# A change to a kernel

A Trainium2 kernel in Tile. Each change is traced through the code before it is run; then its result is given, and at the end why.

## The inputs

From the reference program:

~~~python
D_MODEL = 2048
BATCH = 1
SEQ = 512
DEPTH = 2
CHUNK = 64
N_META = 16
D_A = D_MODEL // 2
CONV_WIDTH = 31
H_B = 8
DH_B = D_MODEL // (2 * H_B)
D_C = D_MODEL // 8
H_IDX = 16
D_IDX = 64
TOPK_MAX = 256
Q_BLOCK = 128
N_BUCKETS = 32
MAX_DISTANCE = 128
D_MIX_EVEN = D_A + H_B * DH_B
EVEN_SPLITS = (D_A, D_A, D_A, H_B * DH_B, D_C, H_B * DH_B, H_IDX * D_IDX, D_IDX, H_IDX)
P_EVEN = sum(EVEN_SPLITS)
H_C = 16
DK_C = D_MODEL // H_C
DV_C = D_MODEL // H_C
D_REC = H_C * DK_C
N_EVEN = (DEPTH + 1) // 2
N_ODD = DEPTH // 2
RMS_EPS = 1e-6
LN_EPS = 1e-5
NEG_INF = -1e30
kernel_name = 'chunk_causal_hybrid_conv_dsa_hgrn2'
_drawn_inputs = setup_inputs
def setup_inputs(seed: int = 0) -> dict:
    key = jax.random.key(seed)
    ks = jax.random.split(key, 20)
    nrm = lambda k, shape, s: jax.random.normal(k, shape, jnp.float32) * s
    return {
        'x': nrm(ks[0], (BATCH, SEQ, D_MODEL), 1.0),
        'meta_tokens': nrm(ks[1], (N_META, D_MODEL), 1.0),
        'norm_gain': 1.0 + nrm(ks[2], (DEPTH, D_MODEL), 0.02),
        'final_norm_gain': 1.0 + nrm(ks[3], (D_MODEL,), 0.02),
        'rel_bias_table': nrm(ks[4], (N_BUCKETS, H_B), 0.5),
        'w_in_even': nrm(ks[5], (N_EVEN, D_MODEL, P_EVEN), D_MODEL ** -0.5),
        'conv_w': nrm(ks[6], (N_EVEN, CONV_WIDTH, D_A), CONV_WIDTH ** -0.5),
        'conv_b': nrm(ks[7], (N_EVEN, D_A), 0.01),
        'conv_ln_gain': 1.0 + nrm(ks[8], (N_EVEN, D_A), 0.02),
        'conv_ln_bias': nrm(ks[9], (N_EVEN, D_A), 0.01),
        'kv_norm_gain': 1.0 + nrm(ks[10], (N_EVEN, D_C), 0.02),
        'w_uk': nrm(ks[11], (N_EVEN, H_B, D_C, DH_B), D_C ** -0.5),
        'w_uv': nrm(ks[12], (N_EVEN, H_B, D_C, DH_B), D_C ** -0.5),
        'w_out_even': nrm(ks[13], (N_EVEN, D_MIX_EVEN, D_MODEL), D_MIX_EVEN ** -0.5),
        'w_in_odd': nrm(ks[14], (N_ODD, D_MODEL, 4 * D_REC), D_MODEL ** -0.5),
        'lb_logits': nrm(ks[15], (DEPTH, D_REC), 0.1),
        'rec_norm_gain': 1.0 + nrm(ks[16], (N_ODD, D_REC), 0.02),
        'w_out_odd': nrm(ks[17], (N_ODD, D_REC, D_MODEL), D_REC ** -0.5),
    }
def setup_inputs(seed=0):
    import zlib
    import numpy as np
    out = dict(_drawn_inputs(seed))
    spreads = {}
    factors = {'norm_gain': 2.893,
     'final_norm_gain': 8.64,
     'conv_b': 8.0,
     'conv_ln_gain': 31.73,
     'conv_ln_bias': 58.231,
     'kv_norm_gain': 8.0,
     'lb_logits': 8.0,
     'rec_norm_gain': 25.773}
    for name, (base, spread) in spreads.items():
        noise = np.random.default_rng([zlib.crc32(name.encode()), seed]).standard_normal(out[name].shape)
        drawn = base * np.exp(spread * noise) if base else spread * noise
        out[name] = __import__('jax').numpy.asarray(drawn.astype(out[name].dtype))
    for name, factor in factors.items():
        out[name] = (out[name] * factor).astype(out[name].dtype)
    return out
~~~

## The kernel

This version passes the check below. Parts that the changes do not touch are left out, as marked.

~~~python
import math
from contextlib import ExitStack
import numpy as np
import concourse.bass as bass
import concourse.bass_isa as bass_isa
import concourse.tile as tile
from concourse import mybir
from concourse._compat import with_exitstack
F32 = mybir.dt.float32
F32R = mybir.dt.float32r
F16 = mybir.dt.float16
U8 = mybir.dt.uint8
I32 = mybir.dt.int32
BF16 = mybir.dt.bfloat16
AF = mybir.ActivationFunctionType
OP = mybir.AluOpType
AX = mybir.AxisListType.X
SEQ = 512
NM = 16
T = SEQ + NM
HT = T // 2
D = 2048
KT = D // 128
HB = 8
NB = 4
TOPK = 128
CW = 31
NEG = -1e30
TAKEN = -3e38
BIG = 3e38
EPS = 1e-6
LN_EPS = 1e-5
BL = 1056
BOFF = 527
LEVELS = (1, 2, 4, 8, 16, 32, 64)
KS, QS = 2.0 ** 14, 1.0
EROLE = {"gt": "em", "gb": "em", "qh": "em", "rstd": "em", "u": "em",
# ... lines 38 to 41 left out
EVEN = "g0 s0 g1 s1 g2 s2 s3 s4 s5 s6 s7 k0 k1 k2 k3 g3 g4 h0 h1 h2 g5 h3 g6 h4 g7 h5 n0 h6 h7".split()
STAGE = ([([128, T], "z", 8)] * 8 + [([128, T], "Kh", 3)] * 3 + [([128, 5, 128], "Vt", 3)] * 3
         + [([128, T], "L", 5)] * 2)
V_G0, V_G1, V_GF = 0, 16, 32
V_CW = 48
V_CB = V_CW + 8 * CW
V_LG = V_CB + 8
V_LB = V_LG + 8
V_KV = V_LB + 8
V_LL0 = V_KV + 2
V_LL1 = V_LL0 + 16
V_RG = V_LL1 + 16
NV = V_RG + 16
S_KW, S_QI, S_C, S_GLU, S_GQ, S_GA = 0, 3, 1, 11, 27, 43
S_OE = 51
S_FQV = 67
S_G = S_FQV + 48
S_OO = S_G + 16
NS = S_OO + 16
@with_exitstack
def trunk_kernel(ctx: ExitStack, tc: tile.TileContext, x: bass.AP, w: bass.AP, wukv: bass.AP,
# ... lines 63 to 65 left out
    V, S, G, P, Q = nc.vector, nc.scalar, nc.gpsimd, nc.tensor, nc.sync
    def band(level):
        return tc.high_priority(level * 1000000)
    WGT, EVAC, SIDE, CONV = 5, 4, 3, 2
    consts = ctx.enter_context(tc.tile_pool(name="consts", bufs=1, side="left"))
    wpool = ctx.enter_context(tc.tile_pool(name="wpool", bufs=3, side="left"))
    main_ps = ctx.enter_context(tc.tile_pool(name="main_ps", bufs=3, space=bass.MemoryType.PSUM))
    side_ps = ctx.enter_context(tc.tile_pool(name="side_ps", bufs=3, space=bass.MemoryType.PSUM))
    dram = ctx.enter_context(tc.tile_pool(name="dram", bufs=1, space=bass.MemoryType.DRAM))
    def cst(shape, dt, name):
        return consts.tile(shape, dt, name=name, bufs=1)
    def ps1():
        return side_ps.tile([128, 512], F32, name="s1", bufs=4)
    def pso():
        return side_ps.tile([128, 512], F32, name="po", bufs=1)
# ... lines 81 to 89 left out
    def ones_of(val, name):
        t = cst([128, 128], F32, name)
        V.memset(t, val)
        return t
# ... lines 94 to 97 left out
    S.activation(ones_h, ones_c, AF.Copy, scale=2.0)
# ... lines 99 to 104 left out
    warm_in = wpool.tile([128, 1024], F16, name="wl", bufs=5)[:, :512]
    V.memset(warm_in, 1.0)
    warm = main_ps.tile([128, 512], F32, name="mps", bufs=3)
# ... lines 108 to 110 left out
    def col(c):
        return vec[:, c:c + 1]
    EXP = float(2 ** 23)
    queued = {}
    def all_sum(out, src, op=None):
        queued["G"] = G.partition_all_reduce(out, src, channels=128, reduce_op=op or bass_isa.ReduceOp.add)
    def half_exponent(u, total):
        V.tensor_scalar(u, total.bitcast(I32), 24, 23, op0=OP.logical_shift_right, op1=OP.logical_shift_left)
    def scale_from(total, name, pool=consts):
        u = pool.tile([128, 1], I32, name=name + "u", bufs=1)
        half_exponent(u, total)
        sc = pool.tile([128, 1], I32, name=name + "s", bufs=1)
        V.tensor_scalar(sc, u, -1.0, 204 * EXP, op0=OP.mult, op1=OP.add)
        back = pool.tile([128, 1], F32, name=name + "b", bufs=1)
        V.tensor_scalar(back, u, 1.0, -27 * EXP, op0=OP.mult, op1=OP.add)
        return sc.bitcast(F32), back
    vmax = cst([128, 8], F32, "vmax")
    vabs = cst([128, 8], F32, "vabs")
    with band(WGT + 1):
        for i, (at, n) in enumerate(((V_G0, 16), (V_G1, 16), (V_LG, 8), (V_LB, 8), (V_KV, 2), (V_RG, 16))):
# ... lines 131 to 133 left out
        V.tensor_tensor(vmax, vmax, vmax, op=OP.mult)
# ... lines 135 to 138 left out
        for i, at in enumerate((V_G0, V_G1)):
            V.tensor_scalar(gains[:, i, :], vec[:, at:at + 16], xscale[i][0], None, op0=OP.mult)
    stat = cst([128, 3, 16], F32, "stat")
# ... lines 142 to 145 left out
    def load_raw(s, pieces=1):
        w32 = wpool.tile([128, 2048], F32, name="w32", bufs=3)
        n = 2048 // pieces
        for i in range(pieces):
            queued["Q"] = Q.dma_start(w32[:, i * n:(i + 1) * n], w[s, :, i * n:(i + 1) * n])
        return w32
    def square_sum(src, ss):
        junk = wpool.tile([128, 2048], BF16, name="junk", bufs=1)
        S.activation(junk[:, :src.shape[-1]], src, AF.Square, accum_out=ss)
    def scales(total, back):
        u = wpool.tile([128, 1], I32, name="u", bufs=4)
        half_exponent(u, total)
        sc = wpool.tile([128, 1], I32, name="sc", bufs=4)
        V.tensor_scalar(sc, u, -1.0, 204 * EXP, op0=OP.mult, op1=OP.add)
        inv = wpool.tile([128, 1], I32, name="inv", bufs=4)
        V.tensor_scalar(inv, u, back, None, op0=OP.add)
        return sc.bitcast(F32), inv.bitcast(F32)
    def split_weights(src, sc):
        hi = wpool.tile([128, 1024], F16, name="wh", bufs=5)
        lo = wpool.tile([128, 1024], F16, name="wl", bufs=5)
        queued["S"] = S.activation(hi, src, AF.Identity, scale=sc)
        V.scalar_tensor_tensor(lo, src, sc, hi, op0=OP.mult, op1=OP.subtract)
        return hi, lo
    def behind(name):
        return tc.issue_after(queued[name].ins) if name in queued else ExitStack()
    def load(s, back, keep=None, known=None, early="S"):
        w32 = load_raw(s)
        if known is None:
            ss = wpool.tile([128, 1], F32, name="ss", bufs=4)
            with behind("S"), behind(early):
                square_sum(w32, ss)
            total = wpool.tile([128, 1], F32, name="tot", bufs=4) if keep is None else keep
            all_sum(total, ss)
            known = scales(total, back)
        sc, inv = known
        halves = [split_weights(w32[:, 1024 * n:1024 * (n + 1)], sc) for n in range(2)]
        return [h[0] for h in halves], [h[1] for h in halves], inv
    flow, clock, tasks = [], [0.0], []
    def at(us, job):
        tasks.append((us, len(tasks), job))
    def catch_up(last=False):
        tasks.sort(key=lambda v: v[:2])
        while tasks and (last or tasks[0][0] < clock[0]):
            us, _, job = tasks.pop(0)
            after = next((i for t, i in flow if t >= us), None)
            with tc.issue_after(after.ins) if after is not None else ExitStack():
                job()
            tasks.sort(key=lambda v: v[:2])
    def bank():
        return main_ps.tile([128, 512], F32, name="mps", bufs=3)
    def columns(wide):
        return (slice(0, HT), slice(HT, T)) if wide else (slice(NM, T),)
    def stripe(s, X, back, wide=True, order=(0, 1), ring=None, keep=None, known=None, early="S"):
        catch_up()
        cols = columns(wide)
        ring = [r or bank for r in ring or (None, None)]
        parts = [(r(), sl) for r, sl in zip(ring, cols)]
        parts = [(p[:, :sl.stop - sl.start], sl) for p, sl in parts]
        with band(WGT), behind("V"):
            hi, lo, inv = load(s, back, keep, known, early)
        queued.pop("V", None)
        for n, half in enumerate(order):
            for o, sl in parts:
                for k in range(8):
                    kt = half * 8 + k
                    xh, xl = X[kt]
                    ws = slice(k * 128, k * 128 + 128)
                    if xh.shape[-1] == SEQ:
                        sl = slice(0, SEQ)
                    P.matmul(o, hi[half][:, ws], xh[:, sl], start=n == 0 and k == 0, stop=False)
                    P.matmul(o, hi[half][:, ws], xl[:, sl], start=False, stop=False)
                    mm = P.matmul(o, lo[half][:, ws], xh[:, sl], start=False, stop=n == 1 and k == 7)
                    clock[0] += 3 * o.shape[-1] / 2350
                    flow.append((clock[0], mm))
        return parts, inv
    def raw_stripes(X, gain, todo):
        jobs = []
        for w32, m, ring in todo:
# ... lines 224 to 236 left out
        return [parts for w32, m, parts in jobs]
    def put(dst, parts, inv):
        o = T - dst.shape[-1]
        for p, sl in parts:
            S.activation(dst[:, sl.start - o:sl.stop - o], p[:dst.shape[0]], AF.Identity, scale=inv)
    def evac(dst, parts, rstd):
        o = T - dst.shape[-1]
        for p, sl in parts:
            V.tensor_tensor(dst[:, sl.start - o:sl.stop - o], p[:dst.shape[0]], rstd[:dst.shape[0], sl],
                            op=OP.mult)
    def split_rounded(pool, src):
        xh = pool.tile([128, T], F32R, name="ch", bufs=2)
        xl = pool.tile([128, T], F32R, name="cl", bufs=2)
        S.activation(xh, src, AF.Identity)
        V.tensor_tensor(xl, src, xh.bitcast(F32), op=OP.subtract)
        return xh, xl
    def split(pair, src, scale):
        xh, xl = pair[:, 0, :], pair[:, 1, :]
        queued["A"] = S.activation(xh, src, AF.Identity, scale=scale)
        V.scalar_tensor_tensor(xl, src, scale, xh, op0=OP.mult, op1=OP.subtract)
        return xh, xl
    def mean_bcast(ones, src, tmp, n=T, ring=(None, None)):
        pieces = []
        step = HT if n == T else n
        for o in range(0, n, step):
            p = (ring[len(pieces)] or ps1)()
            for j, s in enumerate(src):
                P.matmul(p[:, :step], ones, s[:, o:o + step], start=j == 0, stop=j == len(src) - 1)
            pieces.append((p[:, :step], slice(o, o + step)))
        return pieces
    def rstd_from(pieces, dst, eps, tmp=None):
        for p, sl in pieces:
            S.activation(dst[:, sl], p, AF.Ln, bias=eps)
            done = S.activation(dst[:, sl], dst[:, sl], AF.Exp, scale=-0.5)
            if tmp is not None:
                t = tmp[:, sl]
                S.activation(t, dst[:, sl], AF.Square)
                V.scalar_tensor_tensor(t, p, eps, t, op0=OP.add, op1=OP.mult)
                S.activation(t, t, AF.Identity, scale=-0.5, bias=c15)
                V.tensor_tensor(dst[:, sl], dst[:, sl], t, op=OP.mult)
        return done
    bdram = dram.tile([HB, 16, BL], F32, name="bdram")
    mbd = dram.tile([HB, 128, T], F32, name="mbd")
    h1d = dram.tile([KT, 128, T], F32, name="h1d")
    osum = [[dram.tile([128, 1024], F32, name=f"os{p}{i}") for i in range(4)] for p in range(7)]
    esum = [[dram.tile([128, 1024], F32, name=f"es{p}{i}") for i in range(4)] for p in range(8)]
    def sum_steps(sa, sb, d, first=0):
        k1, k2 = slice(first, first + 1024), slice(1024 - first, 2048 - first)
        a1, a2, b1, b2 = w[sa, :, k1], w[sa, :, k2], w[sb, :, k1], w[sb, :, k2]
        return [[(d[0], b1, 0), (d[2], a1, 0)], [(d[0], b2, 1), (d[2], b1, 1)], [(d[1], d[0], 0)],
                [(d[1], a1, 1)], [(d[3], d[1], 0)], [(d[3], a2, 1)]]
    def waves(first, sums, at=0):
        steps = [sum_steps(first + 2 * p, first + 2 * p + 1, d, at) for p, d in enumerate(sums)]
        return [t for h in range(len(sums) + 5) for p in range(len(sums)) if 0 <= h - p < 6 for t in steps[p][h - p]]
    def send(todo, n, name="G"):
        with band(CONV), behind(name):
            for _ in range(min(n, len(todo))):
                dst, src, add = todo.pop(0)
                G.dma_start(dst, src, accum_op=OP.add if add else OP.bypass)
    xp = ctx.enter_context(tc.tile_pool(name="xp", bufs=KT, side="left"))
    r1 = tc.tile_pool(name="r1", bufs=2, side="left")
    E = r1.__enter__()
    ev = ExitStack()
    epools = {"es": E, "ek": E}
    def et(shape, dt, name, bufs):
        return epools[EROLE.get(name, "es")].tile(shape, dt, name=name, bufs=bufs)
    for role in ("ec", "ei", "em"):
        epools[role] = ev.enter_context(tc.tile_pool(name=role, bufs=2, side="right"))
    def wide(dt=F32):
        return E.tile([128, 2 * T], dt, name="pa", bufs=4)
# ... lines 307 to 336 left out
    with band(WGT):
        for k in range(KT):
            t = et([128, T], F32, "sq", 3)
            V.tensor_tensor(t, xin[k], rstd0, op=OP.mult)
            X0.append(split(xp.tile([128, 2, T], F16, name="x", bufs=KT), t, gains[:, 0, k:k + 1]))
        queued["X0"] = queued["A"]
    def bias_rows(h, q0, nq, s0, ns):
        return bass.AP(tensor=bdram.tensor,
                       offset=bdram.offset + h * 16 * BL + s0 - q0 + BOFF,
                       ap=[[BL - 8, nq // 8], [-1, 8], [1, ns]])
    def wk(t):
        return NM + 128 * (t + 1)
    kw = et([128, T], F32, "qh", 2)
    ps, cps = raw_stripes(xin, V_G0, [(wkw, 80, (None, None)), (wc[0], 128, (ps1, ps1))])
    cps = [cps] + raw_stripes(xin, V_G0, [(wc[1], 128, (None, ps1))])
    with band(EVAC):
        evac(kw[:80], ps, rstd0)
    wiT = et([128, NB, NM], F32, "wiT", 1)
    with band(SIDE):
        p = ps1()
        with behind("P"):
          for t in range(NB):
            P.transpose(p[:, t * NM:(t + 1) * NM], kw[64:80, NM + 128 * t:NM + 128 * (t + 1)],
                        ident[64:80, 64:80])
        V.tensor_scalar(wiT.rearrange("p a b -> p (a b)"), p[:, :NB * NM], 1.0 / 32, None, op0=OP.mult)
        ki = et([128, T], F32, "gt", 3)
        G.dma_start(ki[:64], kw[:64])
        G.dma_start(ki[64:], kw[:64])
        kih = epools["ei"].tile([128, T], F32R, name="kih", bufs=1)
        kil = epools["ei"].tile([128, T], F32R, name="kil", bufs=1)
        S.activation(kih, ki, AF.Identity)
        V.tensor_tensor(kil[:64], ki[:64], kih[:64].bitcast(F32), op=OP.subtract)
        V.tensor_tensor(kil[64:], ki[64:], ki[64:], op=OP.subtract)
    back0 = xscale[0][1]
    half0 = cst([128, 1], F32, "half0")
    V.tensor_scalar(half0, back0, -EXP, None, op0=OP.add)
    cn = []
    csq = []
    for j in range(2):
        c = et([128, T], F32, "gb", 2)
        with band(EVAC):
            evac(c, cps[j], rstd0)
# ... lines 379 to 383 left out
    with band(SIDE):
# ... lines 385 to 391 left out
        for o in range(0, BL, 352):
# ... lines 393 to 395 left out
            p = ps1()
            P.matmul(p[:HB, :352], rt, oh[:32, :352], start=True, stop=True)
            S.activation(brow[:HB, :352], p[:HB, :352], AF.Copy)
            G.dma_start(bdram[:, :, o:o + 352], brow[:HB, None, :352].to_broadcast([HB, 16, 352]))
    CX = []
    def latent():
        with band(EVAC):
            rc = et([128, T], F32, "acc", 2)
            pieces = mean_bcast(ones_c, csq, None)
            with behind("T"):
                ready = S.preload_act_table_set("natural_log_exp_and_others")
            with tc.issue_after(ready.ins):
                rstd_from(pieces, rc, eps_r, et([128, T], F32, "sq", 3))
        with band(SIDE):
            for j in range(2):
                V.scalar_tensor_tensor(cn[j], cn[j], col(V_KV + j), rc, op0=OP.mult, op1=OP.mult)
                CX.append(split_rounded(E, cn[j]))
    at(6.0, latent)
    blocks = [(0, NM)] + [(NM + 128 * b, 128) for b in range(NB)]
    def keys_values(pr):
        with band(WGT):
            w32 = wpool.tile([128, 2048], F32, name="w32", bufs=3)[:, :1024]
            Q.dma_start(w32, wukv[pr])
            hi = E.tile([128, 1024], F32R, name="uh", bufs=1)
            lo = E.tile([128, 1024], F32R, name="ul", bufs=1)
            S.activation(hi, w32, AF.Copy)
            V.tensor_tensor(lo, w32, hi.bitcast(F32), op=OP.subtract)
            ss = wpool.tile([128, 1], F32, name="ss", bufs=4)
            square_sum(w32[:, 512:], ss)
            all_sum(stat[:, 2, pr:pr + 1], ss)
        Ks = []
        for hh in range(2):
            Kh = et([128, T], F32, "Kh", 3)
            for half in range(2):
                sl = slice(half * HT, half * HT + HT)
                p = ps1()
                n = 0
                for k in range(2):
                    ws = slice((2 * hh + k) * 128, (2 * hh + k + 1) * 128)
                    for a, b in ((hi, 0), (hi, 1), (lo, 0)):
                        P.matmul(p[:, :HT], a[:, ws], CX[k][b][:, sl], start=n == 0, stop=n == 5)
                        n += 1
                S.activation(Kh[:, sl], p[:, :HT], AF.Copy, scale=128.0 ** -0.5)
            Ks.append(Kh)
        Vs = [et([128, 5, 128], F32, "Vt", 3) for _ in range(2)]
        for Vh in Vs:
            G.memset(Vh[:, 0, :], 0.0)
        for i, (s0, ns) in enumerate(blocks):
            p = ps1()
            n = 0
            for k in range(2):
                ws = slice(512 + k * 256, 512 + (k + 1) * 256)
                for a, b in ((hi, 0), (hi, 1), (lo, 0)):
                    P.matmul(p[:ns, :256], CX[k][b][:, s0:s0 + ns], a[:, ws], start=n == 0, stop=n == 5)
                    n += 1
            for hh in range(2):
                S.activation(Vs[hh][:ns, i, :], p[:ns, hh * 128:(hh + 1) * 128], AF.Copy)
        return Ks, Vs
    M = []
    for t in range(NB):
        m = et([128, wk(t)], F32, f"mask{t}", 1)
        with band(SIDE):
            G.memset(m, 0.0)
            G.memset(m[:64, wk(t) - 64:], NEG)
        M.append(m)
    def scores(j):
        ps, inv = stripe(S_QI + j, X0, back0, wide=False, early="X0" if j == 0 else "S")
        catch_up()
        qab = E.tile([128, 2 * SEQ], F32R, name=("uh", "ul")[j % 2], bufs=1)
# ... lines 465 to 467 left out
        with band(EVAC):
            for q, hi, lw, hf, other in ((qa, qa, ql, lo, up), (qb, ql, qb, up, lo)):
                S.activation(hi[hf], ps[0][0][hf], AF.Identity, scale=inv[hf])
                V.scalar_tensor_tensor(lw[hf], ps[0][0][hf], inv[hf], hi[hf].bitcast(F32),
                                       op0=OP.mult, op1=OP.subtract)
                queued["X"] = G.dma_start(q[other], ql[hf])
        if j:
            send(later, 2, "X")
        def dots(t, hh):
            h, W = 2 * j + hh, wk(t)
            q = (qa, qb)[hh]
            qs = slice(128 * t, 128 * (t + 1))
            with band(SIDE):
                for s0, s1 in (((0, W),) if W <= 512 else ((0, HT), (HT, W))):
                    p = ps1()
                    se = max(s1, s0 + 256)
                    P.matmul(p[:, :se - s0], q[:, qs], kih[:, s0:se], start=True, stop=False)
                    P.matmul(p[:, :se - s0], q[:, qs], kil[:, s0:se], start=False, stop=True)
                    r = et([128, T], F32, "sq", 3)
                    S.activation(r[:, :s1 - s0], p[:, :s1 - s0], AF.Relu)
                    V.scalar_tensor_tensor(M[t][:, s0:s1], r[:, :s1 - s0], wiT[:, t, h:h + 1],
                                           M[t][:, s0:s1], op0=OP.mult, op1=OP.add)
        for t in range(NB):
            for hh in range(2):
                at(clock[0] + (7.0 if j else 14.0) + 1.2 * (2 * t + hh), lambda t=t, hh=hh: dots(t, hh))
    def select(t):
        with band(SIDE):
            for _ in range(TOPK // 8):
                m8 = et([128, 8], F32, "m8", 2)
                V.max(m8, M[t])
                V.match_replace(M[t], m8, M[t], TAKEN)
            V.tensor_scalar(M[t], M[t], -2e38, NEG, op0=OP.is_gt, op1=OP.mult)
            queued["K"] = V.memset(M[t][:64, wk(t) - 64:], NEG)
    def select_later(t):
        at(clock[0] + 9.0 + 2.4 * t, lambda: select(t))
    Z = []
    def glu(i):
# ... lines 505 to 525 left out
    def gate(s, name, keep=None, known=None):
        ps, inv = stripe(s, X0, back0, keep=keep, known=known)
        catch_up()
        dst = et([128, T], F32, name, 2)
        a = et([128, T], F32, "gt", 3)
        with band(EVAC):
            put(a, ps, inv)
            S.activation(dst, a, AF.Tanh, scale=0.5)
            V.scalar_tensor_tensor(dst, dst, 1.0, a, op0=OP.add, op1=OP.mult)
        return dst
    MB = []
    def attend(h, qh, gb, Kh, Vt):
        state = {}
        base = clock[0]
        def softmax(t, nq, q0, W):
            e = et([128, T], F32, "L", 5)
            queued[f"B{h}"] = G.dma_start(e[:nq, :W], bias_rows(h, q0, nq, 0, W))
            if t < NB:
                queued["B"] = G.dma_start(e[:, :W], M[t], accum_op=OP.add)
            L = e
            st = et([128, 4], F32, "st", 3)
            parts = ((0, W),) if W <= 512 else ((0, HT), (HT, W))
            for i, (s0, s1) in enumerate(parts):
                p = ps1()
                P.matmul(p[:nq, :s1 - s0], qh[:, q0:q0 + nq], Kh[:, s0:s1], start=True, stop=True)
                V.tensor_tensor_reduce(L[:nq, s0:s1], p[:nq, :s1 - s0], e[:nq, s0:s1], -1.0,
                                       st[:nq, i - 1:i] if i else BIG, OP.add, OP.min,
                                       st[:nq, i:i + 1])
            i = len(parts) - 1
            S.activation(L[:nq, :W], L[:nq, :W], AF.Exp, bias=st[:nq, i:i + 1], scale=-1.0,
                         accum_out=st[:nq, 2:3])
            V.reciprocal(st[:nq, 3:4], st[:nq, 2:3])
            S.activation(L[:nq, :W], L[:nq, :W], AF.Identity, scale=st[:nq, 3:4])
            return L
        def rows(t):
            with band(SIDE):
                if t == NB:
                    state[t] = softmax(t, NM, 0, NM)
                else:
                    state[t] = softmax(t, 128, NM + 128 * t, wk(t))
        def turn(t):
            L = state[t]
            with band(SIDE):
                pt = et([128, 5, 128], F32, "pt", 2)
                p = ps1()
                if t == NB:
                    P.transpose(p[:NM, :NM], L[:NM, :NM], ident[:NM, :NM])
                    V.tensor_copy(pt[:NM, 0, :NM], p[:NM, :NM])
                else:
                    for j in range(t + 1):
                        P.transpose(p[:, j * 128:(j + 1) * 128], L[:, NM + 128 * j:NM + 128 * (j + 1)], ident)
                    S.activation(pt[:, 1:t + 2, :], p[:, :128 * (t + 1)], AF.Copy)
                    p = ps1()
                    P.transpose(p[:, :128], L[:, :128], ident)
                    S.activation(pt[:, 0, :], p[:, :128], AF.Copy)
            state[t] = pt
        def values(t):
            pt = state[t]
            with band(SIDE):
                if t < NB:
                    if t == 0:
                        state["o"] = pso()
                    for j in range(t + 2):
                        P.matmul(state["o"][:, 128 * t:128 * (t + 1)], Vt[:, j, :], pt[:, j, :],
                                 start=j == 0, stop=j == t + 1)
                    if t == NB - 1:
                        mb = state["mb"] = et([128, T], F32, "L", 5)
                        V.tensor_tensor(mb[:, NM:], state["o"], gb[:, NM:], op=OP.mult)
                    return
                mb = state["mb"]
                p = ps1()
                P.matmul(p[:, :NM], Vt[:NM, 0, :], pt[:NM, 0, :NM], start=True, stop=True)
                V.tensor_tensor(mb[:, :NM], p[:, :NM], gb[:, :NM], op=OP.mult)
                if h < 7:
                    Q.dma_start(mbd[h], mb)
                else:
                    MB.append(mb)
        for t in range(NB + 1):
            start = base + ((3.0, 8.0, 13.0, 20.0, 22.0)[t] if h == 0 else 3.0 + 3.6 * t)
            at(start, lambda t=t: rows(t))
            at(start + 6.0, lambda t=t: turn(t))
            at(start + 8.5, lambda t=t: values(t))
    def head(h):
        def both():
            with band(SIDE):
                kv.append(keys_values(h // 2))
        if h % 2 == 0:
            at(clock[0] + 10.0, both)
        gb = gate(S_GQ + 2 * h, "gb", stat[:, 1, h:h + 1])
        aside(1, True)
        ps, inv = stripe(S_GQ + 2 * h + 1, X0, back0)
        catch_up()
        aside(1, True)
        qh = et([128, T], F32, "qh", 2)
        with band(EVAC):
            put(qh, ps, inv)
        attend(h, qh, gb, kv[-1][0][h % 2], kv[-1][1][h % 2])
    kv = []
    gas = cst([128, 24], F32, "gas")
    gaq = cst([128, 4, 10], I32, "gaq")
    gasum = gaq[:, 3, :].bitcast(F32)
    seen = []
    left = [(S_GA + i, n) for i in range(8) for n in range(2)] + [(S_OE + i, n) for i in range(4) for n in range(2)]
    def foreseen(sl, src):
        with band(EVAC):
            V.tensor_reduce(gasum[:, sl], src, axis=AX, op=OP.add)
            all_sum(gasum[:, sl], gasum[:, sl])
            half_exponent(gaq[:, 0, sl], gasum[:, sl])
            V.tensor_scalar(gaq[:, 1, sl], gaq[:, 0, sl], -1.0, 204 * EXP, op0=OP.mult, op1=OP.add)
    def foresee():
        with band(CONV), behind("S"):
            while seen:
                square_sum(*seen.pop(0))
            if left:
                s, n = left.pop(0)
                raw = wide()[:, :1024]
                S.dma_start(raw, w[s, :, 1024 * n:1024 * (n + 1)])
                seen.append((raw, gas[:, 23 - len(left):24 - len(left)]))
        if len(left) == 7:
            foreseen(slice(0, 8), gas[:, :16].rearrange("p (a b) -> p a b", b=2))
            V.tensor_scalar(gaq[:, 2, :8], gaq[:, 0, :8], back0, None, op0=OP.add)
    def aside(n, late):
        send(later, n)
        if late:
            foresee()
    rz = None
    def layer_norm():
        def mean():
            with band(CONV):
# ... lines 655 to 659 left out
                with band(EVAC):
                    for p, sl in mean_bcast(ones_a, [zs], None):
                        S.activation(mu[:, sl], p, AF.Copy)
                vs_ = et([128, T], F32, "acc", 2)
                for i in range(8):
                    V.tensor_tensor(Z[i], Z[i], mu, op=OP.subtract)
                    if i == 0:
                        S.activation(vs_, Z[i], AF.Square)
# ... lines 668 to 672 left out
        def spread(vs_):
            nonlocal rz
            with band(EVAC):
                rz = et([128, T], F32, "acc", 2)
                rstd_from(mean_bcast(ones_a, [vs_], None), rz, eps_l)
        kept = []
        at(clock[0] + 14.0, lambda: kept.append(mean()))
        at(clock[0] + 32.0, lambda: spread(kept[0]))
    def mix_scale():
        with band(SIDE):
            sums = cst([128, 8], F32, "mxb")
            for i in range(3):
                V.tensor_reduce(sums[:, i:i + 1], stat[:, i, :], axis=AX, op=OP.add)
            c = [sums[:, i:i + 1] for i in range(8)]
            sq = [vmax[:, i:i + 1] for i in range(6)]
            V.tensor_scalar(c[3], sq[2], 2048.0, None, op0=OP.mult)
            V.scalar_tensor_tensor(c[3], sq[3], 2.0, c[3], op0=OP.mult, op1=OP.add)
# ... lines 690 to 711 left out
    XA = [None] * 8
    PA, PB, PC, PD = ([None] * 8 for _ in range(4))
    def stage(i):
        if i == 7:
            XA[i] = MB[0]
            return
        shape, dt, name, bufs = (([128, CW - 1 + T], F32, "u", 2), ([128, T], F32R, "kih", 1),
                                 ([128, T], F32R, "kil", 1))[(0, 0, 1, 2, 0, 0, 1)[i]]
        XA[i] = et(shape, dt, name, bufs)[:, :T].bitcast(F32)
        with band(SIDE), behind("B6" if i < 4 else "B7"):
            G.dma_start(XA[i], mbd[i])
    whole, parts = [], []
    def form(half=False):
        if half:
            return parts.pop(0)
        if not whole:
            return xp.tile([128, 2, T], F16, name="x", bufs=KT)
        return whole.pop(0)()
    def slot(name, shape, bufs, dt=F32):
        def get():
            t = et(shape, dt, name, bufs)
            if len(shape) > 2:
                t = t.rearrange("p a b -> p (a b)")
            return t[:, :T].bitcast(F16).rearrange("p (a b) -> p a b", a=2)
        return get
    def attention_form(i):
        x = XA[i]
        with band(SIDE):
            V.tensor_tensor(x[:, t2], x[:, t1], x[:, t2], op=OP.subtract)
            if i % 2 == 0:
                pairs_of.append(wide().bitcast(F16).rearrange("p (c a b) -> p c a b", c=2, a=2))
            PA[i] = split(pairs_of[-1][:, i % 2], x, mxq[1])
    def mixed_forms(i):
        x, z = XA[i], MA[i]
        with band(SIDE):
            PB[i] = split(form(), z, mxq[0])
            V.scalar_tensor_tensor(z[:, t2], x[:, t2], 2.0, z[:, t2], op0=OP.mult, op1=OP.add)
            V.scalar_tensor_tensor(x[:, t1], x[:, t1], 2.0, z[:, t2], op0=OP.mult, op1=OP.subtract)
            V.tensor_tensor(z[:, t1], z[:, t1], z[:, t2], op=OP.subtract)
            PC[i] = split(form(), z, mxq[0])
            if not parts:
                last = xp.tile([128, 2, T], F16, name="x", bufs=KT).rearrange("p a b -> p (a b)")
                parts.extend(last[:, c * T:(c + 1) * T].rearrange("p (a b) -> p a b", a=2) for c in range(2))
            PD[i] = split(form(True), x[:, t1], mxq[0])
    pairs_of = []
    whole.extend(slot(n, [128, T], 2, F32R) for n in ("ch", "ch", "cl", "cl"))
    KV = [slot("Kh", [128, T], 3), slot("Vt", [128, 5, 128], 3)]
    whole.extend(KV * 2)
    whole.extend([slot("L", [128, T], 5)] * 4 + [slot("pt", [128, 5, 128], 2)] * 2 + KV)
    for name in ("uh", "ul"):
        u = E.tile([128, 1024], F32R, name=name, bufs=1).bitcast(F16)
        parts.extend(u[:, c * T:(c + 1) * T].rearrange("p (a b) -> p a b", a=2) for c in range(3))
    MA = []
# ... lines 765 to 785 left out
    r2 = tc.tile_pool(name="r2", bufs=1, side="right", reuse_waits="tile")
    r2p = r2.__enter__()
    up = tc.tile_pool(name="up", bufs=2, side="right", reuse_waits="tile")
    U = up.__enter__()
    rstd1 = r2p.tile([128, T], F32, name="rstd1", bufs=1)
    back1 = xscale[1][1]
    gss = r2p.tile([128, 16, 2], F32, name="gss", bufs=1)
    gstat = r2p.tile([128, 16], F32, name="gstat", bufs=1)
    oss = r2p.tile([128, 16, 2], F32, name="oss", bufs=1)
    raws = []
    def early_load(s):
        for o in (0, 1024):
            raw = ht([128, 1024], F32, "gw", 2)
            S.dma_start(raw, w[s, :, o:o + 1024])
            raws.append(raw)
    H1 = []
    HIN = []
    def residual0(name="h1", bufs=12):
        hin = U.tile([128, T], F32, name=name, bufs=bufs)
        G.dma_start(hin, x[len(HIN)])
        HIN.append(hin)
    with band(EVAC), behind("B7"):
        residual0("h0", 2)
        residual0("h0", 2)
        acc1 = U.tile([128, T], F32, name="acc1", bufs=1)
        U.tile([128, 1024], F32, name="w4", bufs=4)
        U.tile([128, T], F32, name="sq1", bufs=2)
# ... lines 813 to 815 left out
    def half_load(src):
        if not spare:
            t = wpool.tile([128, 2048], F32, name="w32", bufs=3)
            spare.extend((t[:, 1024:], t[:, :1024]))
        t = spare.pop()
        Q.dma_start(t, src)
        return t
    def product(p, ws, xs, start=True, stop=True, resume=True):
        hi, lo = ws
        for k in range(8):
            sl = slice(k * 128, k * 128 + 128)
            xh, xl = xs[k]
            for i, (wt, xt) in enumerate(((hi, xh), (hi, xl), (lo, xh))):
                P.matmul(p, wt[:, sl], xt, start=start and k == i == 0, stop=stop and k == 7 and i == 2,
                         skip_group_check=stop and not start and resume)
    def cut(X, sl):
        return [(xh[:, sl], xl[:, sl]) for xh, xl in X]
    def add(dst, p, scale):
        return V.scalar_tensor_tensor(dst, p, scale, dst, op0=OP.mult, op1=OP.add)
    def first_square(n):
        nonlocal done
        if n == 0:
            done = S.activation(acc1, HIN[n], AF.Square)
        else:
            sq = U.tile([128, T], F32, name="sq1", bufs=2)
            done = S.activation(sq, HIN[n], AF.Square)
            V.tensor_tensor(acc1, acc1, sq, op=OP.add)
        S.dma_start(h1d[n], HIN[n])
    def fourth(src):
        t = U.tile([128, 1024], F32, name="w4", bufs=4)
        Q.dma_start(t, src)
        return t
    def pair_begin(p):
        w11, w12, w22 = w[S_OE + 2 * p, :, 1024:], w[S_OE + 2 * p, :, :1024], w[S_OE + 2 * p + 1, :, :1024]
        with band(WGT):
            w11, s1 = half_load(w11), half_load(esum[p][0])
            ninv = wpool.tile([128, 1], F32, name="ninv", bufs=4)
# ... lines 853 to 857 left out
            else:
                w12, w22 = fourth(w12), fourth(w22)
                ss = wpool.tile([128, 4], F32, name="ss4", bufs=2)
# ... lines 861 to 863 left out
                one = wpool.tile([128, 2], F32, name="ss", bufs=4)
# ... lines 865 to 869 left out
    def pair_corner(p, raw, scale, ring):
# ... lines 871 to 879 left out
        with band(EVAC):
            c1 = U.tile([128, T], F32, name="sq1", bufs=2)[:, :HT]
# ... lines 882 to 901 left out
        for bank_, wt, xs, first, dst, scl in ((b, s2, u2, True, ha[:, t2], ninv), (a, w12, x21, False, ha[:, t1], inv),
                                               (b, s3, z3, False, hb[:, t2], inv), (c, s4, x22, False, ha[:, t2], inv),
                                               (b, w22, z4, False, hb[:, t1], inv)):
# ... lines 905 to 937 left out
    with band(WGT):
        for n in range(KT):
            t = U.tile([128, 1024], F32, name="w4", bufs=4)[:, :T]
            V.tensor_tensor(t, H1[n], rstd1, op=OP.mult)
            X1.append(split(xp.tile([128, 2, T], F16, name="x", bufs=KT), t, gains[:, 1, n:n + 1]))
    up.__exit__(None, None, None)
    r1.__exit__(None, None, None)
    hp = ctx.enter_context(tc.tile_pool(name="hp", bufs=2, side="left", reuse_waits="tile"))
    def ht(shape, dt, name, bufs=1):
        return hp.tile(shape, dt, name=name, bufs=bufs)
# ... lines 948 to 950 left out
        V.tensor_tensor(lmx, l0, l1, op=OP.max)
        loglb = ht([128, 16], F32, "loglb")
        log1m = ht([128, 16], F32, "log1m")
        V.tensor_tensor(loglb, l1, lmx, op=OP.subtract)
        V.tensor_tensor(log1m, l0, lmx, op=OP.subtract)
# ... lines 956 to 959 left out
        V.tensor_tensor(le0, le0, le1, op=OP.add)
        S.activation(le0, le0, AF.Ln)
        V.tensor_tensor(loglb, loglb, le0, op=OP.subtract)
        V.tensor_tensor(log1m, log1m, le0, op=OP.subtract)
# ... lines 964 to 973 left out
    ON = []
    nlev = [0]
    def halves(ap, m):
        v = ap.rearrange("p (n a m) -> p n a m", a=2, m=m)
        return v[:, :, 0, :], v[:, :, 1, :]
    def split16(hi, lo, src, scale):
        S.activation(hi, src, AF.Copy, scale=scale)
        V.scalar_tensor_tensor(lo, src, scale, hi, op0=OP.mult, op1=OP.subtract)
    def pairs(out, kh, kl, qh, ql):
        P.matmul(out, kh, qh, start=True, stop=False)
        P.matmul(out, kh, ql, start=False, stop=False)
        return P.matmul(out, kl, qh, start=False, stop=True)
    def rec_head(h, fz, q, v):
# ... lines 987 to 989 left out
        S.activation(a, a, AF.Exp, scale=-1.0)
        S.activation(a, a, AF.Ln, bias=1.0)
        b = ht([128, T], F32, "tb", 2)
        V.scalar_tensor_tensor(b, fz, 0.0, a, op0=OP.max, op1=OP.add)
        k = ht([128, T], F32, "k", 2)
        S.activation(k, b, AF.Exp, scale=-1.0, bias=log1m[:, hc])
        V.scalar_tensor_tensor(a, fz, 0.0, a, op0=OP.min, op1=OP.subtract)
# ... lines 997 to 1001 left out
        S.activation(sg, sg, AF.Exp, scale=-1.0)
        S.activation(sg, sg, AF.Ln, bias=1.0)
        S.activation(sg, sg, AF.Exp, scale=-1.0)
        V.tensor_tensor(q, q, sg, op=OP.mult)
# ... lines 1006 to 1014 left out
        A = ht([128, NB, 128], F32, "A", 2)
        kb, fb = k[:, NM:], f[:, NM:]
        def parts(slot, m, kall, q0):
            kh, kl, qh, ql = cur
            sel = (lambda t: t) if kall else (lambda t: halves(t, m)[0])
            split16(sel(kh[:, slot, :]), sel(kl[:, slot, :]), sel(kb), KS)
            split16(*[t[:, slot, :].rearrange("p (n m) -> p n m", m=m) for t in (qh, ql)], q0, QS)
        def products():
            kh, kl, qh, ql = cur
            p = ps1()
            def slot(i):
                for j in range(NB):
                    ks, qs = slice(128 * j, 128 * (j + 1)), slice(64 * j, 64 * (j + 1))
                    last = pairs(p[:, 256 * i + 64 * j:256 * i + 64 * (j + 1)], kh[:, i, ks], kl[:, i, ks],
                                 qh[:, i, qs], ql[:, i, qs])
                return last
            with tc.issue_after(slot(1).ins):
                slot(0)
            return p
# ... lines 1034 to 1096 left out
        V.tensor_tensor(sl, sq, sh.bitcast(F32), op=OP.subtract)
        rs = ht([128, SEQ], F32, "rs", 1)
        p = ps1()
        P.matmul(p, ones_h, sh, start=True, stop=False)
        P.matmul(p, ones_h, sl, start=False, stop=True)
        rstd_from([(p, slice(0, SEQ))], rs, eps_r)
        V.tensor_tensor(on, o, rs, op=OP.mult)
# ... lines 1104 to 1113 left out
        for dst, i in ((fz, 0), (q, 1), (v, 2)):
# ... lines 1115 to 1128 left out
    HS = SEQ // 2
    MO = [None] * 16
    FA = [None] * 8
    FB = [None] * 8
    SLOTS = ["kt0h", "kt0l", "kt1h", "kt1l", "sh", "sl"] + [n for n in ("vt", "kk", "A", "f", "k") for _ in range(2)]
    SHAPE = {"vt": [128, 5, 128], "kk": [128, 4, 128], "A": [128, 4, 128], "f": [128, T], "k": [128, T],
             "sh": [128, SEQ], "sl": [128, SEQ]}
    def form_slot(name):
        if name not in SHAPE:
            return ht([128, 2, SEQ], F16, name)
        t = ht(SHAPE[name], F32, name, 1 if name in ("sh", "sl") else 2)
        if len(t.shape) > 2:
            t = t.rearrange("p a b -> p (a b)")
        return t[:, :SEQ].bitcast(F16).rearrange("p (a b) -> p a b", a=2)
# ... lines 1143 to 1146 left out
        V.tensor_reduce(gsum, gss, axis=AX, op=OP.add)
# ... lines 1148 to 1153 left out
        V.tensor_scalar(ginv, gu, back1, None, op0=OP.add)
# ... lines 1155 to 1161 left out
    def group(i):
        xa, xb = ON[i], ON[8 + i]
        t1, t2 = slice(0, HS), slice(HS, SEQ)
        with band(SIDE):
            MO[i] = split(ht([128, 2, SEQ], F16, "on", 9), xa, gs[:, 1:2])
            MO[8 + i] = split(ht([128, 2, SEQ], F16, "on8", 9), xb, gs[:, 1:2])
            V.tensor_tensor(xa[:, t1], xa[:, t1], xa[:, t2], op=OP.subtract)
            V.tensor_tensor(xa[:, t2], xa[:, t2], xb[:, t2], op=OP.subtract)
            V.tensor_tensor(xb[:, t2], xb[:, t2], xa[:, t1], op=OP.add)
            V.tensor_tensor(xb[:, t1], xb[:, t1], xb[:, t2], op=OP.subtract)
            FA[i] = split(form_slot(SLOTS[2 * i]), xa, gs[:, 1:2])
            FB[i] = split(form_slot(SLOTS[2 * i + 1]), xb, gs[:, 1:2])
# ... lines 1174 to 1176 left out
    def pair_scales(c):
        sl = slice(4 * c, 4 * c + 4)
        with band(EVAC):
            V.tensor_reduce(oq[:, 0, sl], oss[:, 8 * c:8 * c + 8, :].rearrange("p (a b) c -> p a (b c)", b=2),
                            axis=AX, op=OP.add)
            all_sum(oq[:, 1, sl], oq[:, 0, sl])
            u = ht([128, 4], I32, "ou", 2)
            half_exponent(u, oq[:, 1, sl])
            V.tensor_scalar(osci[:, sl], u, -1.0, 204 * EXP, op0=OP.mult, op1=OP.add)
            V.tensor_scalar(oinvi[:, sl], u, oback, None, op0=OP.add)
            V.tensor_scalar(oninv[:, sl], oinv[:, sl], -1.0, None, op0=OP.mult)
    ahead = 0
    def early_square():
        nonlocal ahead
        for c in range(2):
            square_sum(raws.pop(0), oss[:, ahead, c:c + 1])
        ahead += 1
        if ahead < KT:
            early_load(S_OO + ahead)
        if ahead % 8 == 0:
            pair_scales(ahead // 16)
# ... lines 1198 to 1215 left out
    H2 = [None] * KT
    def add_square(n, sl, gain=True):
        h2 = H2[n]
        if n == 0:
            S.activation(acc2[:, sl], h2[:, sl], AF.Square)
            sq = None
        else:
            sq = ht([128, SEQ], F32, "q", 2)
            last = S.activation(sq[:, sl], h2[:, sl], AF.Square)
            if n < KT - 1:
                V.tensor_tensor(acc2[:, sl], acc2[:, sl], sq[:, sl], op=OP.add)
        S.activation(h2[:, sl], h2[:, sl], AF.Identity, scale=col(V_GF + n))
        return (sq, last) if n == KT - 1 else None
    def residual(n):
        H2[n] = xp.tile([128, SEQ], F32, name="x", bufs=KT)
        G.dma_start(H2[n], h1d[n, :, NM:])
    def pair_weights(p):
        sa, sb, d = S_OO + 2 * p, S_OO + 2 * p + 1, osum[p]
        with band(WGT):
            return [split_weights(half_load(v), osc[:, p:p + 1])
                    for v in (w[sa, :, :1024], d[0], d[1], w[sa, :, 1024:], d[2], d[3], w[sb, :, 1024:])]
# ... lines 1237 to 1241 left out
        w11, s1, s2, w12, s3, s4, w22 = pair_weights(p)
# ... lines 1243 to 1280 left out
    with band(WGT):
        for n in (KT - 2, KT - 1):
            residual(n)
        W = {n: load(S_OO + n, oback, known=(osc[:, 7:8], oinv[:, 7:8])) for n in (KT - 2, KT - 1)}
    for c in range(2):
# ... lines 1286 to 1306 left out
        with band(EVAC if c else SIDE):
            at = 0
            for g, size in enumerate((4, 4, 4, 2, 2) if c else (2,) * 8):
                if c == 0:
                    o = ht([128, T], F32, "ta" if g % 2 else "fz", 2)
                elif g < 3:
                    o = wpool.tile([128, 2048], F32, name="w32", bufs=3)
                else:
                    o = wpool.tile([128, 1024], F16, name=("wh", "wl")[g - 3], bufs=5).bitcast(F32)
# ... lines 1316 to 1321 left out
def _bucket(d):
    n = np.abs(d)
    b = np.minimum(n, 8)
    for lim in (12, 16, 23, 32, 46, 64, 91):
        b = b + (n >= lim)
    return b + 16 * (d > 0)
# ... lines 1328 to 1334 left out
    at = 0
# ... lines 1336 to 1360 left out
    def cols(v):
        return np.asarray(v).reshape(-1, 128).T
# ... lines 1363 to 1379 left out
_ORDER = ["x", "w", "wukv", "vecs", "relt", "onehot", "ident", "lmask"]
def kernel(**inputs):
# ... lines 1382 to 1387 left out
    for name in _ORDER:
        arrays[f"in_{name}_dram"] = lay[name]
        args.append(nc.dram_tensor(f"in_{name}_dram", lay[name].shape,
                                   mybir.dt.from_np(lay[name].dtype), kind="ExternalInput").ap())
    args.append(nc.dram_tensor("out_0_dram", (KT, 128, SEQ), F32, kind="ExternalOutput").ap())
# ... lines 1393 to 1398 left out
~~~

## The check

Each version is built for the chip and then run in the instruction-level simulator with its race detector on. The run must end, and the outputs must be finite and agree with the reference within bounds. A version can fail by a data race, a semaphore race, a deadlock, NaN or inf, wrong values, a read of memory that it has not written, or a refusal by the build. The simulator fills memory that was never written with NaN and refuses most reads of bytes that still belong to an earlier tile. Tile gives a tile its slot at its first write; tiles of one tag take their slots in the order in which the code first writes them, while other ready work may be reordered; a deadlock over slots is found when the kernel is built.

## Change 1, to the kernel above

~~~diff
--- before.py
+++ after.py
@@ -412,6 +412,9 @@
                 CX.append(split_rounded(E, cn[j]))
     at(6.0, latent)
     blocks = [(0, NM)] + [(NM + 128 * b, 128) for b in range(NB)]
+    vq = cst([128, 3, 4], I32, "vq")
+    def halved(t):
+        return t.rearrange("p a b -> p (a b)").bitcast(F16).rearrange("p (a c b) -> p a c b", a=5, c=2)
     def keys_values(pr):
         with band(WGT):
             w32 = wpool.tile([128, 2048], F32, name="w32", bufs=3)[:, :1024]
@@ -423,6 +426,13 @@
             ss = wpool.tile([128, 1], F32, name="ss", bufs=4)
             square_sum(w32[:, 512:], ss)
             all_sum(stat[:, 2, pr:pr + 1], ss)
+            vs, vi = vq[:, 0, pr:pr + 1], vq[:, 1, pr:pr + 1]
+            bound = vq[:, 2, pr:pr + 1].bitcast(F32)
+            V.scalar_tensor_tensor(bound, stat[:, 2, pr:pr + 1], 257.0, vmax[:, 4:5], op0=OP.mult, op1=OP.mult)
+            half_exponent(vi, bound)
+            V.tensor_scalar(vs, vi, -1.0, 204 * EXP, op0=OP.mult, op1=OP.add)
+            V.tensor_scalar(vi, vi, 1.0, 36 * EXP, op0=OP.mult, op1=OP.add)
+            vs, vi = vs.bitcast(F32), vi.bitcast(F32)
         Ks = []
         for hh in range(2):
             Kh = et([128, T], F32, "Kh", 3)
@@ -437,9 +447,9 @@
                         n += 1
                 S.activation(Kh[:, sl], p[:, :HT], AF.Copy, scale=128.0 ** -0.5)
             Ks.append(Kh)
-        Vs = [et([128, 5, 128], F32, "Vt", 3) for _ in range(2)]
+        Vs = [halved(et([128, 5, 128], F32, "Vt", 3)) for _ in range(2)]
         for Vh in Vs:
-            G.memset(Vh[:, 0, :], 0.0)
+            G.memset(Vh[:, 0], 0.0)
         for i, (s0, ns) in enumerate(blocks):
             p = ps1()
             n = 0
@@ -449,8 +459,11 @@
                     P.matmul(p[:ns, :256], CX[k][b][:, s0:s0 + ns], a[:, ws], start=n == 0, stop=n == 5)
                     n += 1
             for hh in range(2):
-                S.activation(Vs[hh][:ns, i, :], p[:ns, hh * 128:(hh + 1) * 128], AF.Copy)
-        return Ks, Vs
+                src = p[:ns, hh * 128:(hh + 1) * 128]
+                S.activation(Vs[hh][:ns, i, 0, :], src, AF.Identity, scale=vs[:ns])
+                V.scalar_tensor_tensor(Vs[hh][:ns, i, 1, :], src, vs[:ns], Vs[hh][:ns, i, 0, :],
+                                       op0=OP.mult, op1=OP.subtract)
+        return Ks, [(Vh, vi) for Vh in Vs]
     M = []
     for t in range(NB):
         m = et([128, wk(t)], F32, f"mask{t}", 1)
@@ -534,7 +547,7 @@
             V.scalar_tensor_tensor(dst, dst, 1.0, a, op0=OP.add, op1=OP.mult)
         return dst
     MB = []
-    def attend(h, qh, gb, Kh, Vt):
+    def attend(h, qh, gb, Kh, Vt, vi):
         state = {}
         base = clock[0]
         def softmax(t, nq, q0, W):
@@ -566,18 +579,22 @@
         def turn(t):
             L = state[t]
             with band(SIDE):
-                pt = et([128, 5, 128], F32, "pt", 2)
+                pt = halved(et([128, 5, 128], F32, "pt", 2))
+                def both(dst, src):
+                    S.activation(dst[0], src, AF.Copy, scale=KS)
+                    V.scalar_tensor_tensor(dst[1], src, KS, dst[0], op0=OP.mult, op1=OP.subtract)
                 p = ps1()
                 if t == NB:
                     P.transpose(p[:NM, :NM], L[:NM, :NM], ident[:NM, :NM])
-                    V.tensor_copy(pt[:NM, 0, :NM], p[:NM, :NM])
+                    both([pt[:NM, 0, c, :NM] for c in range(2)], p[:NM, :NM])
                 else:
                     for j in range(t + 1):
                         P.transpose(p[:, j * 128:(j + 1) * 128], L[:, NM + 128 * j:NM + 128 * (j + 1)], ident)
-                    S.activation(pt[:, 1:t + 2, :], p[:, :128 * (t + 1)], AF.Copy)
+                    both([pt[:, 1:t + 2, c, :] for c in range(2)],
+                         p[:, :128 * (t + 1)].rearrange("p (a b) -> p a b", b=128))
                     p = ps1()
                     P.transpose(p[:, :128], L[:, :128], ident)
-                    S.activation(pt[:, 0, :], p[:, :128], AF.Copy)
+                    both([pt[:, 0, c, :] for c in range(2)], p[:, :128])
             state[t] = pt
         def values(t):
             pt = state[t]
@@ -586,16 +603,18 @@
                     if t == 0:
                         state["o"] = pso()
                     for j in range(t + 2):
-                        P.matmul(state["o"][:, 128 * t:128 * (t + 1)], Vt[:, j, :], pt[:, j, :],
-                                 start=j == 0, stop=j == t + 1)
+                        for a, b in ((0, 0), (0, 1), (1, 0)):
+                            P.matmul(state["o"][:, 128 * t:128 * (t + 1)], Vt[:, j, a, :], pt[:, j, b, :],
+                                     start=j == a == b == 0, stop=j == t + 1 and a == 1)
                     if t == NB - 1:
                         mb = state["mb"] = et([128, T], F32, "L", 5)
-                        V.tensor_tensor(mb[:, NM:], state["o"], gb[:, NM:], op=OP.mult)
+                        V.scalar_tensor_tensor(mb[:, NM:], state["o"], vi, gb[:, NM:], op0=OP.mult, op1=OP.mult)
                     return
                 mb = state["mb"]
                 p = ps1()
-                P.matmul(p[:, :NM], Vt[:NM, 0, :], pt[:NM, 0, :NM], start=True, stop=True)
-                V.tensor_tensor(mb[:, :NM], p[:, :NM], gb[:, :NM], op=OP.mult)
+                for a, b in ((0, 0), (0, 1), (1, 0)):
+                    P.matmul(p[:, :NM], Vt[:NM, 0, a, :], pt[:NM, 0, b, :NM], start=a == b == 0, stop=a == 1)
+                V.scalar_tensor_tensor(mb[:, :NM], p[:, :NM], vi, gb[:, :NM], op0=OP.mult, op1=OP.mult)
                 if h < 7:
                     Q.dma_start(mbd[h], mb)
                 else:
@@ -604,7 +623,7 @@
             start = base + ((3.0, 8.0, 13.0, 20.0, 22.0)[t] if h == 0 else 3.0 + 3.6 * t)
             at(start, lambda t=t: rows(t))
             at(start + 6.0, lambda t=t: turn(t))
-            at(start + 8.5, lambda t=t: values(t))
+            at(start + 9.6, lambda t=t: values(t))
     def head(h):
         def both():
             with band(SIDE):
@@ -619,7 +638,7 @@
         qh = et([128, T], F32, "qh", 2)
         with band(EVAC):
             put(qh, ps, inv)
-        attend(h, qh, gb, kv[-1][0][h % 2], kv[-1][1][h % 2])
+        attend(h, qh, gb, kv[-1][0][h % 2], *kv[-1][1][h % 2])
     kv = []
     gas = cst([128, 24], F32, "gas")
     gaq = cst([128, 4, 10], I32, "gaq")
~~~

### Trace

1. Hunks in order.
 - Hunk 1 adds the constant tile `vq` [128,3,4] I32 and `halved`, an F16 view [128,5,2,128] of a [128,5,128] F32 tile.
 - Hunk 2, in `keys_values`, computes `bound`, `vs`, `vi` in columns `pr` of `vq`.
 - Hunk 3 makes the two `Vt` tiles F16 hi/lo views and changes the memset.
 - Hunk 4 writes V as hi (ScalarE) and lo (VectorE) and returns `(Vh, vi)`.
 - Hunk 5 adds the argument `vi` to `attend`.
 - Hunk 6 writes `pt` as a scaled hi/lo pair in `turn`.
 - Hunk 7 uses three matmuls per product in `values` and multiplies by `vi`.
 - Hunk 8 moves `values(t)` from `start + 8.5` to `start + 9.6`.
 - Hunk 9 unpacks the pair in `head`.

2. Does the view fit? 5·128 F32 is 640 words, so 1280 F16, and 5·2·128 = 1280. Tag, tile size and buffer counts stay (`"Vt"` 3, `"pt"` 2). `vq` holds 48 bytes per partition. The view adds no space and stays inside its tile.

3. Are the scales right? `vmax` column 4 belongs to `V_KV`, fifth in the list, and `V.tensor_tensor(vmax, vmax, vmax, op=OP.mult)` squares it; the lines reducing it are partly left out, but `mix_scale` uses the columns as squared maxima. A normalised latent has squared norm at most 256·gain², so |v|² stays below `bound`. With biased exponent E, `half_exponent` gives floor(E/2) in the exponent field. `vs` has exponent field 204 − floor(E/2), a scale that keeps |v| below about 2^14.5 = 23170, inside F16. Its inverse has field floor(E/2)+50; dividing by KS = 2^14 gives +36, which is `36 * EXP`. `vs` is computed before `vi` is overwritten. All values are multiples of 2^23, exact in the fp32 ALU. The arithmetic closes.

4. Are the operands legal? `V.scalar_tensor_tensor(Vs[hh][:ns, i, 1, :], src, vs[:ns], ...)` has one PSUM tensor input and one SBUF tensor; the pointer scalar is SBUF, starting at partition 0 like the rest. The Trainium skill's PSUM page allows one PSUM tensor input for VectorE. The outputs are F16 in SBUF, so the 4-byte PSUM write rule does not apply. The memset is on SBUF, legal for GpSimd. In `values`, `state["o"]` and `p[:, :NM]` are each the only PSUM input of their instruction.

5. Is every byte written before being read? `G.memset(Vh[:, 0], 0.0)` clears both halves of block 0 on all 128 partitions, then the 16-row block fills rows 0–15. Blocks 1–4 write 128 rows in both halves. For t = 0, `pt[:, 1:2, c, :]` and `pt[:, 0, c, :]` are written, and j = 0, 1 read. For t = 3, blocks 1–4 and 0 are written and j runs 0–4. For t = 4 only [:16, 0, c, :16] is written and read. No unwritten byte is met.

6. Are the accumulation flags right? For t = 0: the first matmul (j=0,a=0,b=0) starts; (0,1), (1,0) continue; at j = 1 the pair (1,0) stops. `start=j == a == b == 0` is true only for the first one. Groups of different t share the `po` bank but each finishes within its `values(t)`, and a start clears bits and not data, as the skill's PSUM page states. This closes.

7. Does the new time 9.6 alter the emission order? `catch_up` sorts tasks by `us` and traces them in that order, so times decide the order in which tiles of one tag are written. Clock per wide stripe: 2 halves × 2 parts × 8 k = 32 steps of 3·264/2350 = 0.33702, so 10.7847. One head has two wide stripes, gate and q: 21.5694. `aside`, `send` and `foresee` do not move the clock.

8. The `EVEN` order contains "h0 h1 h2" in sequence, so nothing between them moves the clock. Let `base` of head 0 be B. Head 1 ends at B + 21.5694, where `head(2)` begins and runs `at(clock[0] + 10.0, both)`: `both` stands at B + 31.5694. For h = 0 the last task has start = B + 22.0. Before the change `values(4)` stood at B + 30.5, ahead of `both`. After it stands at B + 31.6, which is 0.031 behind `both`. For the other even heads `values(4)` is at 3 + 14.4 + 9.6 = 27.0 after the base, below 31.57, so of the even heads only head 0 is overtaken.

9. When are they traced? After the gate stripe of head 2 the clock is B + 32.354, past both times, so that `catch_up` pops `both` first, then `values(4)` of head 0. At the earlier `catch_up`, at B + 21.57, neither is due. Thus `keys_values(1)` is traced before the last reader of head 0's `Vt`.

10. Does this matter for slots? Tag `"Vt"` has three: head 0 and head 1 hold two, `Vs[0]` of pair 1 takes the third, and `Vs[1]` needs one freed. Head 0's tile is released only after all of its accessors, including `P.matmul(p[:, :NM], Vt[:NM, 0, a, :], ...)` in the later-traced `values(4)`. Head 1's tile is still needed by head 1's own `values`, up to 27 after its base, traced later too. Neither slot is free before later-traced work runs.

11. Could `values(4)` of head 0 run ahead of the waiting write, since ready work may be reordered? It first needs a PSUM tile, `p = ps1()`, tag `"s1"`, 4 slots, given in code order. In `keys_values(1)` the V loop asks for five `ps1` tiles. Each is read for `hh` 0 and 1; the `hh = 1` reads write `Vs[hh][:ns, i, 0, :]`, which waits for the `Vs[1]` slot. So blocks 0–3 hold all four slots unreleased, and block 4 cannot get one. `values(4)`'s `p` comes after block 4's in the tag, so it waits as well.

12. The cycle: `Vs[1]` waits for head 0's `Vt` release; that waits for `values(4)`; that waits for an `s1` slot behind block 4; that waits for block 0's release; that waits for writes into `Vs[1]`. Could the Kh part break it? Those `ps1` tiles come earlier and are released by writes to `Kh`; head 0's `Kh` last reader is `rows(4)` at B + 22, traced earlier, so they finish and free nothing further.

13. Remaining place: hunk 9 passes `(Vh, vi)` by `*kv[-1][1][h % 2]`, matching the six parameters. `kv[-1]` in `head` is read after `both`, which the gate's `catch_up` ran. This is consistent.

14. Weighing: the arithmetic, views, flags and operands hold. The one fault is the moved time of `values`, which places the second pair's V tiles ahead of head 0's last read; the slot cycle follows from code order and not from a particular schedule. The forecast is that the build stops on a slot deadlock before any value is computed.

Verdict before the run: it deadlocks (chance of passing: 6 in 100).

### Result

The version deadlocked.

~~~text
DeadlockException: Deadlock detected!
Tile Vt_4321 (needed by I-4323, InstMemset from kernel.py::452) is waiting for a slot of tag 'Vt' (without tag= or offset=, a tile's tag is its name) of pool 'r1' (bufs=3); all of that tag's slots are held by Vt_3528, Vt_3529, Vt_4320.
Tile gb_4395 (needed by I-4399, InstActivation from kernel.py::546) is waiting for a slot of tag 'gb' (without tag= or offset=, a tile's tag is its name) of pool 'em' (bufs=2); all of that tag's slots are held by gb_3587, gb_3872.
Tile s1_4368 (needed by I-4369, InstMatmult from kernel.py::459) is waiting for a slot of tag 's1' (without tag= or offset=, a tile's tag is its name) of pool 'side_ps' (bufs=4); all of that tag's slots are held by s1_4324, s1_4335, s1_4346, s1_4357.
Tile uh_5902 (needed by I-5904, InstActivation from kernel.py::424) is waiting for a slot of tag 'uh' (without tag= or offset=, a tile's tag is its name) of pool 'r1' (bufs=1); all of that tag's slots are held by uh_4274.
Tile qh_5338 (needed by I-5339, InstActivation from kernel.py::241) is waiting for a slot of tag 'qh' (without tag= or offset=, a tile's tag is its name) of pool 'em' (bufs=2); all of that tag's slots are held by qh_4067, qh_4613.
Tile w32_6319 (needed by I-6320, InstDMACopy from kernel.py::150) is waiting for a slot of tag 'w32' (without tag= or offset=, a tile's tag is its name) of pool 'wpool' (bufs=3); all of that tag's slots are held by w32_5900, w32_6025, w32_6152.
Tile wh_6042 (needed by I-6044, InstActivation from kernel.py::166) is waiting for a slot of tag 'wh' (without tag= or offset=, a tile's tag is its name) of pool 'wpool' (bufs=5); all of that tag's slots are held by wh_5523, wh_5527, wh_5768, wh_5772, wh_6038.
Tile mps_5509 (needed by I-5555, InstMatmult from kernel.py::215) is waiting for a slot of tag 'mps' (without tag= or offset=, a tile's tag is its name) of pool 'main_ps' (bufs=3); all of that tag's slots are held by mps_5214, mps_5215, mps_5508.
[cut]
~~~

## Trying a fix

Steps 8 to 12 found it. Vt_4321 is `Vs[1]` of pair 1, whose memset at line 452 waits; s1_4368 at line 459 is block 4's tile, behind four held `s1` slots. `at(start + 9.6` set it off. Head 0's last `values` must be traced before `both`.

~~~diff
--- before.py
+++ after.py
@@ -624,5 +624,5 @@
             at(start, lambda t=t: rows(t))
             at(start + 6.0, lambda t=t: turn(t))
-            at(start + 9.6, lambda t=t: values(t))
+            at(start + 8.5, lambda t=t: values(t))
     def head(h):
         def both():
~~~

Head 0's last `values` stands at 30.5 after its base, 1.07 before `both` at 31.57, so its `Vt` reader is traced first. The order of all tasks and tile tags is again that of the passing kernel, while the F16 pairs and scales stay. No tile is added beyond the 48 bytes of `vq`. What remains is a fault the deadlock hid: a refused view or a value out of bounds, though the arithmetic and operand forms recount well. Chance of passing: 92 in 100.

The patched version passed the check.

The run confirms that with `start + 8.5` the slot cycle is gone and that the F16 pairs, scales and matmul flags satisfy the check; the patched version was not run on a chip. The patch cures the fault by restoring the old task order. It gives up all of hunk 8's delay, although by the code any offset below 9.569 keeps head 0's last `values` ahead of `both`; none of those was tried.

## Why change 1 failed

Slots of a tag go in code order, and `catch_up` makes that order from the task times, so a reader that frees a tag's slot is safe when it can itself run and stands before the task that needs the slot. Standing behind that task is fatal only where the reader itself waits for something the blocked task holds or precedes, as `values(4)` does here for an `s1` slot behind block 4's. The "must" in the text on the fix is therefore true of this code with its `s1` order, and is not a rule for every late reader. The rule comes from Tile's slot allocation and the sort in `catch_up`. In the passing kernel head 0's last `values` stood at B + 30.5, ahead of `both` at B + 31.569; only that margin of 1.069 protected these lines.

On a chip. The build stops while the instructions are being ordered, so no program exists and nothing reaches a chip.

The trace in hindsight. Steps 7 to 12 decided it, and they hold: the times 31.6 and 31.569 follow from the code. Step 3 rested on left-out lines for the reduction into `vmax`, and step 8 took the order of the heads from the `EVEN` string, since the loop that walks it is left out. The patched version differs from the failing one only in the time of `values`, so the scales, the F16 views, the operands and the accumulation flags of steps 2 to 6 pass the check too. The trace named no second fault, and the run showed none.

To carry over. When a change moves the time of a deferred task, recompute its place against every other task in the sorted list, and check whether a task that takes a tag's last slots is now traced before the last reader that must free one; if so, check whether that reader can still run while the task waits.
